# Attention inner loop: softmax normalisation moved ahead of the probability transpose, value product emitted directly in transposed layout

A Trainium2 kernel in raw Bass, reviewed for correctness before it was run.

## The reference

~~~python
import jax, jax.numpy as jnp
from jax import lax
import numpy as np
D_MODEL = 1024
BATCH = 1
SEQ = 1024
DEPTH = 1
HEAD_DIM = 64
N_ATTN_HEADS = 12
ATTN_WIDTH = N_ATTN_HEADS * HEAD_DIM
CONV_CHANNELS = D_MODEL // 4
MIX_WIDTH = ATTN_WIDTH + CONV_CHANNELS
IN_WIDTH = 3 * ATTN_WIDTH + 2 * CONV_CHANNELS
CONV_WIDTH = 31
DILATED_BRANCHES = ((128, 1), (512, 4), (2048, 16))
ATTN_BLOCK = 128
ROPE_THETA = 500000.0
ROPE_DIM = HEAD_DIM // 4
N_EXPERTS = 32
TOP_K = 4
D_FF = D_MODEL
SWIGLU_LIMIT = 7.0
SWIGLU_ALPHA = 1.702
MOE_BLOCK = 128
PLE_DIM = 256
NORM_EPS = 1e-6
kernel_name = "hymba_dilated_conformer_moe_ple_layer"
def rms_norm(x, g):
    xf = x.astype(jnp.float32)
    y = xf * lax.rsqrt(jnp.mean(xf * xf, axis=-1, keepdims=True) + NORM_EPS)
    return (y * g.astype(jnp.float32)).astype(x.dtype)
def layer_norm(x, g, b):
    xf = x.astype(jnp.float32)
    mu = jnp.mean(xf, axis=-1, keepdims=True)
    var = jnp.mean(jnp.square(xf - mu), axis=-1, keepdims=True)
    y = (xf - mu) * lax.rsqrt(var + NORM_EPS)
    return (y * g.astype(jnp.float32) + b.astype(jnp.float32)).astype(x.dtype)
def partial_rotary(t, positions):
    half = ROPE_DIM // 2
    inv_freq = ROPE_THETA ** (-jnp.arange(0, ROPE_DIM, 2, dtype=jnp.float32) / ROPE_DIM)
    ang = positions.astype(jnp.float32)[..., None] * inv_freq
    cos = jnp.cos(ang)[:, :, None, :]
    sin = jnp.sin(ang)[:, :, None, :]
    tr = t[..., :ROPE_DIM].astype(jnp.float32)
    t1, t2 = tr[..., :half], tr[..., half:]
    rot = jnp.concatenate([t1 * cos - t2 * sin, t2 * cos + t1 * sin], axis=-1)
    return jnp.concatenate([rot.astype(t.dtype), t[..., ROPE_DIM:]], axis=-1)
def banded_causal_attention(q, k, v, window):
    n, length, h, dh = q.shape
    blk = ATTN_BLOCK
    nb = -(-length // blk)
    pad = nb * blk - length
    if pad:
        cfg = ((0, 0), (0, pad), (0, 0), (0, 0))
        q, k, v = jnp.pad(q, cfg), jnp.pad(k, cfg), jnp.pad(v, cfg)
    qb = q.reshape(n, nb, blk, h, dh)
    kb = k.reshape(n, nb, blk, h, dh)
    vb = v.reshape(n, nb, blk, h, dh)
    zk = jnp.zeros_like(kb[:, :1])
    kk = jnp.concatenate([jnp.concatenate([zk, kb[:, :-1]], axis=1), kb], axis=2)
    vv = jnp.concatenate([jnp.concatenate([zk, vb[:, :-1]], axis=1), vb], axis=2)
    s = jnp.einsum('nbqhd,nbkhd->nbhqk', qb, kk, preferred_element_type=jnp.float32)
    s = s * (HEAD_DIM ** -0.5)
    qi = jnp.arange(blk)[:, None]
    kj = jnp.arange(2 * blk)[None, :]
    dist = qi + blk - kj
    bidx = jnp.arange(nb)[:, None, None]
    valid = (dist >= 0) & (dist <= window) & (bidx * blk + kj - blk >= 0)
    s = jnp.where(valid[None, :, None], s, -jnp.inf)
    m = jnp.max(s, axis=-1, keepdims=True)
    e = jnp.exp(s - m)
    den = jnp.sum(e, axis=-1, keepdims=True)
    o = jnp.einsum('nbhqk,nbkhd->nbqhd', (e / den).astype(v.dtype), vv,
                   preferred_element_type=jnp.float32)
    lse = (m + jnp.log(den))[..., 0]
    o = o.reshape(n, nb * blk, h, dh)[:, :length]
    lse = lse.transpose(0, 1, 3, 2).reshape(n, nb * blk, h)[:, :length]
    return o, lse
def dilated_attention(q, k, v):
    b, s, h, dh = q.shape
    outs, lses = [], []
    for window, dil in DILATED_BRANCHES:
        sub = s // dil
        def to_sub(t):
            return t.reshape(b, sub, dil, h, dh).transpose(0, 2, 1, 3, 4).reshape(b * dil, sub, h, dh)
        o, l = banded_causal_attention(to_sub(q), to_sub(k), to_sub(v), window // dil)
        outs.append(o.reshape(b, dil, sub, h, dh).transpose(0, 2, 1, 3, 4).reshape(b, s, h, dh))
        lses.append(l.reshape(b, dil, sub, h).transpose(0, 2, 1, 3).reshape(b, s, h))
    wts = jax.nn.softmax(jnp.stack(lses, axis=0), axis=0)
    return jnp.sum(wts[..., None] * jnp.stack(outs, axis=0), axis=0)
def conformer_conv(c, w_dw, b_dw, g_ln, b_ln):
    a, g = jnp.split(c, 2, axis=-1)
    glu = a * jax.nn.sigmoid(g)
    y = lax.conv_general_dilated(glu, w_dw, window_strides=(1,),
                                 padding=[(CONV_WIDTH - 1, 0)],
                                 dimension_numbers=('NWC', 'WIO', 'NWC'),
                                 feature_group_count=CONV_CHANNELS)
    y = y + b_dw
    y = layer_norm(y, g_ln, b_ln)
    return jax.nn.silu(y)
def moe_ffn(xt, w_router, b_router, w_gate_up, b_gate_up, w_down, b_down):
    t, d = xt.shape
    g = MOE_BLOCK
    logits = (xt @ w_router + b_router).astype(jnp.float32)
    top_val, top_idx = lax.top_k(logits, TOP_K)
    gates = jax.nn.softmax(top_val, axis=-1)
    flat_e = top_idx.reshape(-1)
    flat_tok = jnp.repeat(jnp.arange(t, dtype=jnp.int32), TOP_K)
    flat_g = gates.reshape(-1)
    order = jnp.argsort(flat_e)
    se, stok, sg = flat_e[order], flat_tok[order], flat_g[order]
    counts = jnp.bincount(flat_e, length=N_EXPERTS)
    padded = (counts + g - 1) // g * g
    start = jnp.cumsum(counts) - counts
    pend = jnp.cumsum(padded)
    pstart = pend - padded
    dest = pstart[se] + jnp.arange(t * TOP_K, dtype=jnp.int32) - start[se]
    cap = t * TOP_K + N_EXPERTS * g
    buf_tok = jnp.full((cap,), t, dtype=jnp.int32).at[dest].set(stok)
    buf_g = jnp.zeros((cap,), jnp.float32).at[dest].set(sg)
    n_blk = cap // g
    blk_e = jnp.minimum(jnp.searchsorted(pend, jnp.arange(n_blk) * g, side='right'), N_EXPERTS - 1)
    x_pad = jnp.concatenate([xt, jnp.zeros((1, d), xt.dtype)], axis=0)
    xb = x_pad[buf_tok].reshape(n_blk, g, d)
    def expert_rows(args):
        rows, e = args
        gu = rows @ w_gate_up[e] + b_gate_up[e]
        gate = jnp.minimum(gu[:, :D_FF], SWIGLU_LIMIT)
        up = jnp.clip(gu[:, D_FF:], -SWIGLU_LIMIT, SWIGLU_LIMIT)
        hid = (up + 1.0) * (gate * jax.nn.sigmoid(gate * SWIGLU_ALPHA))
        return hid @ w_down[e] + b_down[e]
    yb = lax.map(expert_rows, (xb, blk_e))
    y = jax.ops.segment_sum(yb.reshape(cap, d).astype(jnp.float32) * buf_g[:, None],
                            buf_tok, num_segments=t + 1)[:t]
    return y.astype(xt.dtype)
def setup_inputs(seed: int = 0) -> dict:
    key = jax.random.key(seed)
    ks = jax.random.split(key, 24)
    f32 = jnp.float32
    nrm = lambda k, shape, scale: jax.random.normal(k, shape, f32) * scale
    gain = lambda k, shape: 1.0 + 0.05 * jax.random.normal(k, shape, f32)
    x = jax.random.normal(ks[0], (BATCH, SEQ, D_MODEL), f32)
    p = jax.random.normal(ks[1], (DEPTH, BATCH, SEQ, PLE_DIM), f32)
    offsets = jax.random.randint(ks[2], (BATCH, 1), 0, 4096, dtype=jnp.int32)
    positions = offsets + jnp.arange(SEQ, dtype=jnp.int32)[None, :]
    return {
        "x": x,
        "p": p,
        "positions": positions,
        "g_mix_pre": gain(ks[3], (DEPTH, D_MODEL)),
        "w_in": nrm(ks[4], (DEPTH, D_MODEL, IN_WIDTH), D_MODEL ** -0.5),
        "w_dw": nrm(ks[5], (DEPTH, CONV_WIDTH, 1, CONV_CHANNELS), CONV_WIDTH ** -0.5),
        "b_dw": nrm(ks[6], (DEPTH, CONV_CHANNELS), 0.01),
        "g_conv_ln": gain(ks[7], (DEPTH, CONV_CHANNELS)),
        "b_conv_ln": nrm(ks[8], (DEPTH, CONV_CHANNELS), 0.01),
        "w_out": nrm(ks[9], (DEPTH, MIX_WIDTH, D_MODEL), MIX_WIDTH ** -0.5),
        "g_mix_post": gain(ks[10], (DEPTH, D_MODEL)),
        "g_ffn_pre": gain(ks[11], (DEPTH, D_MODEL)),
        "w_router": nrm(ks[12], (DEPTH, D_MODEL, N_EXPERTS), D_MODEL ** -0.5),
        "b_router": nrm(ks[13], (DEPTH, N_EXPERTS), 0.01),
        "w_gate_up": nrm(ks[14], (DEPTH, N_EXPERTS, D_MODEL, 2 * D_FF), D_MODEL ** -0.5),
        "b_gate_up": nrm(ks[15], (DEPTH, N_EXPERTS, 2 * D_FF), 0.01),
        "w_down": nrm(ks[16], (DEPTH, N_EXPERTS, D_FF, D_MODEL), D_FF ** -0.5),
        "b_down": nrm(ks[17], (DEPTH, N_EXPERTS, D_MODEL), 0.01),
        "g_ffn_post": gain(ks[18], (DEPTH, D_MODEL)),
        "w_ple": nrm(ks[19], (DEPTH, PLE_DIM, D_MODEL), PLE_DIM ** -0.5),
        "w_ple_gate": nrm(ks[20], (DEPTH, D_MODEL, D_MODEL), D_MODEL ** -0.5),
        "g_ple_post": gain(ks[21], (DEPTH, D_MODEL)),
    }
def reference(x, p, positions, g_mix_pre, w_in, w_dw, b_dw, g_conv_ln, b_conv_ln, w_out,
              g_mix_post, g_ffn_pre, w_router, b_router, w_gate_up, b_gate_up, w_down, b_down,
              g_ffn_post, w_ple, w_ple_gate, g_ple_post):
    b, s, d = x.shape
    h = x
    for i in range(DEPTH):
        u = rms_norm(h, g_mix_pre[i])
        proj = u @ w_in[i]
        q = proj[..., :ATTN_WIDTH].reshape(b, s, N_ATTN_HEADS, HEAD_DIM)
        k = proj[..., ATTN_WIDTH:2 * ATTN_WIDTH].reshape(b, s, N_ATTN_HEADS, HEAD_DIM)
        v = proj[..., 2 * ATTN_WIDTH:3 * ATTN_WIDTH].reshape(b, s, N_ATTN_HEADS, HEAD_DIM)
        c = proj[..., 3 * ATTN_WIDTH:]
        q = partial_rotary(q, positions)
        k = partial_rotary(k, positions)
        attn = dilated_attention(q, k, v).reshape(b, s, ATTN_WIDTH).astype(h.dtype)
        conv = conformer_conv(c, w_dw[i], b_dw[i], g_conv_ln[i], b_conv_ln[i])
        mix = jnp.concatenate([attn, conv.astype(h.dtype)], axis=-1) @ w_out[i]
        h = h + rms_norm(mix, g_mix_post[i])
        u = rms_norm(h, g_ffn_pre[i])
        ffn = moe_ffn(u.reshape(b * s, d), w_router[i], b_router[i], w_gate_up[i],
                      b_gate_up[i], w_down[i], b_down[i]).reshape(b, s, d)
        h = h + rms_norm(ffn, g_ffn_post[i])
        ple = (p[i] @ w_ple[i]) * jax.nn.sigmoid(h @ w_ple_gate[i])
        h = h + rms_norm(ple, g_ple_post[i])
    return h
_drawn_inputs = setup_inputs
def setup_inputs(seed=0):
    import zlib
    import numpy as np
    out = dict(_drawn_inputs(seed))
    spreads = {}
    factors = {'b_gate_up': 8.0, 'b_down': 8.0}
    for name, (base, spread) in spreads.items():
        noise = np.random.default_rng([zlib.crc32(name.encode()), seed]).standard_normal(out[name].shape)
        drawn = base * np.exp(spread * noise) if base else spread * noise
        out[name] = __import__('jax').numpy.asarray(drawn.astype(out[name].dtype))
    for name, factor in factors.items():
        out[name] = (out[name] * factor).astype(out[name].dtype)
    return out
~~~

## The kernel before

This version passed the check below.

Parts that the change does not touch are left out, as marked.

~~~python
from contextlib import ExitStack
import concourse.bass as bass
from concourse import mybir
P = 128
F32 = mybir.dt.float32
F32R = mybir.dt.float32r
I32 = mybir.dt.int32
U32 = mybir.dt.uint32
ALU = mybir.AluOpType
ACT = mybir.ActivationFunctionType
T = 1024
D = 1024
NT = T // P
KD = D // P
HEADS = 12
HD = 64
AW = HEADS * HD
PAIRS = HEADS // 2
CC = 256
TAPS = 31
TAPS_PER_PAIR = (TAPS - 1) // PAIRS
E = 32
TOPK = 4
DFF = 1024
PLE = 256
EPS = 1e-6
LIMIT = 7.0
ALPHA = 1.702
NEG = -1.0e30
BLK = 2 * P
MAX_ITEMS = E + T * TOPK // (BLK + 1)
MAX_BLOCKS = E + T * TOPK // P
PIECES = 12
RAW = 6
HI = 6
LO = 4
GROUP = 32
TWO_PI = 6.283185307179586
# ... lines 39 to 41 left out
ROUND = 1.5 * 2.0 ** 23
PI_IN = 3.1415925
# ... lines 44 to 49 left out
def layer(nc, x, p_in, positions, g_mix_pre, w_in, w_dw, b_dw, g_conv_ln, b_conv_ln, w_out, g_mix_post,
# ... lines 51 to 53 left out
    with outer:
        stack = [outer]
        def sb(name, shape, dt=F32):
            return stack[-1].enter_context(nc.sbuf_tensor(name, shape, dt))
        def sem(name):
            return outer.enter_context(nc.semaphore(name))
        bank = outer.enter_context(nc.psum_tensor("bank", [P, 8, 512], F32))
        def banks(b, n=1):
            return bank[:, b:b + n, :].rearrange("p b c -> p (b c)")
        h1_dram = nc.dram_tensor("h1_scratch", (T, D), F32, kind="Internal").ap()
        u2_dram = nc.dram_tensor("u2_scratch", (T, D), F32, kind="Internal").ap()
        list_dram = nc.dram_tensor("token_list", (E * T, 1), I32, kind="Internal").ap()
        y_dram = nc.dram_tensor("expert_rows", (MAX_BLOCKS * P, D), F32, kind="Internal").ap()
        bias_dram = nc.dram_tensor("bias_parts", (E, 2, 3 * D), F32, kind="Internal").ap()
        tab_dram = nc.dram_tensor("item_table", (P, 8), I32, kind="Internal").ap()
# ... lines 69 to 85 left out
        xall = sb("xall", [P, NT, D])
        mixT = xall
        uT = sb("uT", [P, KD, T])
        mid = ExitStack()
        pre.enter_context(mid)
        stack.append(mid)
        wq = sb("wq", [P, KD, P])
        wk = sb("wk", [P, KD, P])
        qraw = sb("qraw", [P, T])
        rotc = sb("rotc", [P, T])
        qsw = sb("qsw", [P, T])
        qT = [sb(f"qT{i}", [P, T]) for i in range(2)]
        kT = [sb(f"kT{i}", [P, T]) for i in range(2)]
        S = [sb(f"S{i}", [P, T]) for i in range(4)]
        PT = sb("PT", [P, 2, 2, 512])
        mlog = sb("mlog", [P, T])
        cosT = sb("cosT", [P, T])
        sinT = sb("sinT", [P, T])
        glu = sb("glu", [P, 2, TAPS - 1 + T])
        conv = sb("conv", [P, 2, T])
        o_sb = small[:, 0:2 * P].rearrange("p (i n) -> p i n", i=2)
        stat = small[:, 2 * P:2 * P + 64]
        gpre = small[:, 320:320 + KD]
        wdw = small[:, 336:336 + 2 * TAPS].rearrange("p (c k) -> p c k", c=2)
        cvec = small[:, 400:406].rearrange("p (k c) -> p k c", k=3)
        wconv = raw[:, 0:2].rearrange("p a b c -> p (a b c)").rearrange("p (k n) -> p k n", k=KD)
        V = raw[:, 0:3].rearrange("p a b c -> p (a b c)").rearrange("p (t n) -> p t n", t=NT)
        wv = xall[:, 0:PAIRS].rearrange("p a b -> p (a b)").rearrange("p (k n) -> p k n", k=KD)
        bias_all = raw[:, 3:6].rearrange("p a b c -> p (a b c)")[0:E, 0:3 * D]
        bias_top = raw[:, 3:6].rearrange("p a b c -> p (a b c)")[0:E, 3 * D:6 * D]
        stack.pop()
        mid.close()
        proj = ExitStack()
        pre.enter_context(proj)
        stack.append(proj)
        wout = uT[:, :, :]
# ... lines 122 to 138 left out
        M = sb("M", [P, E])
# ... lines 140 to 234 left out
        swap_in = sem("swap_in")
        cos_part = sem("cos_part")
        rot_step = sem("rot_step")
        qk_ready = sem("qk_ready")
        v_done = sem("v_done")
        v_ready = sem("v_ready")
        s_done = sem("s_done")
        mask_done = sem("mask_done")
        negmax = sem("negmax")
        exp_done = sem("exp_done")
        pt_done = sem("pt_done")
        pt_act = sem("pt_act")
        pt_dve = sem("pt_dve")
        pv_done = sem("pv_done")
        rden_done = sem("rden_done")
        o_ready = sem("o_ready")
        ot_done = sem("ot_done")
        mix_ready = sem("mix_ready")
        ln_dve = sem("ln_dve")
        ln_pe = sem("ln_pe")
        ln_act = sem("ln_act")
        stage2_end = sem("stage2_end")
        wout_in = sem("wout_in")
        vec3_in = sem("vec3_in")
        xr_in = [sem(f"xr_in{i}") for i in range(2)]
        stage_a = sem("stage_a")
        out_done = sem("out_done")
        a3 = sem("a3")
        d3 = sem("d3")
        u2t_done = sem("u2t_done")
        u2t_ready = sem("u2t_ready")
        logit_done = sem("logit_done")
# ... lines 267 to 323 left out
        EXPERT, ROW, TWO, NTWO, LIVE, BEFORE, START, YROW = range(8)
        ITEM_MAX = {EXPERT: E - 1, ROW: E * T - BLK, TWO: 1, NTWO: MAX_ITEMS, LIVE: 1, BEFORE: MAX_ITEMS,
# ... lines 326 to 334 left out
        TWO_STEP = 37
        TABLE_STEP = 43
        STEPS = PAIRS * NT
# ... lines 338 to 356 left out
        MEAN = {4 * NT + 6: 0, 4 * NT + 7: 1}
        VAR = {5 * NT + 1: 0, 5 * NT + 2: 1}
        SQUARES, ROOT, AFFINE, GATES, CONV_OUT = 5 * NT, 5 * NT + 3, 5 * NT + 4, 5 * NT + 5, 5 * NT + 6
        def col(v, n):
            return v.rearrange("(k p) -> p k", p=P)
        def expert_piece(sp, e, c, slot):
            dst = raw[:, slot]
            if c < 8:
                j, half = c // 2, c % 2
                rows = w_gate_up[0, bass.ds(e, 1), half * 512:half * 512 + 512, :].rearrange(
                    "e (k p) n -> p (e k) n", p=P)
                sp.dma_start(dst[:, :, 0:256], rows[:, :, j * 256:j * 256 + 256]).then_inc(raw_in[slot], 16)
                sp.dma_start(dst[:, :, 256:512],
                             rows[:, :, DFF + j * 256:DFF + j * 256 + 256]).then_inc(raw_in[slot], 16)
            else:
                r = c - 8
                rows = w_down[0, bass.ds(e, 1), r * 256:r * 256 + 256, :].rearrange(
                    "e (k p) n -> p (e k) n", p=P)
                sp.dma_start(dst.rearrange("p (k d) n -> p k (d n)", k=2), rows).then_inc(raw_in[slot], 16)
        def raw_value(n, c):
            first = 32
# ... lines 378 to 419 left out
        def experts_pe(pe):
# ... lines 421 to 434 left out
            def gate_bank_free(blocks, n, b, q, k, k1):
# ... lines 436 to 439 left out
                else:
                    pe.wait_ge(y_used[1][q], k1)
                    pe.wait_ge(gu_used[0], 4 * n)
            def bias_row(dst, q, b, kind):
                mm = pe.matmul(dst, one_r[:], bsp[:, q * 512:q * 512 + 512], start=True, stop=False)
                if b == 0 and q in (3, 5):
                    mm.then_inc(bias_used[kind], 1)
            def three(dst, stat_hi, stat_lo, b, kt, c, w, last):
                hi, lo = whi[:, c % HI, w], wlo[:, c % LO, w]
                pe.matmul(dst, stat_hi[:, b, kt], hi, start=False, stop=False)
# ... lines 450 to 517 left out
            items.run(body)
            pe.transpose(banks(7)[:, 0:P], ident, ident).then_inc(stage4_end, 1)
            pe.wait_ge(stage4_end, 4)
        def out_pe(pe):
# ... lines 522 to 543 left out
        def act_fin(act):
            act.activation(ysb[:, 0, 0:1], ysb[:, 0, 1:2], ACT.Copy).then_inc(stage4_end, 1)
            act.wait_ge(stage4_end, 4)
            def ffn_part(i, s):
# ... lines 548 to 553 left out
            def columns5(i, s):
                act.wait_ge(t5_done, 2 * i + s + 1)
                act.activation(h2T[:].rearrange("p k n -> p (k n)"), banks(0, 2), ACT.Copy).then_inc(t5_ready, 1)
                act.activation(pT[:].rearrange("p k n -> p (k n)"), banks(2)[:, 0:2 * P], ACT.Copy).then_inc(t5_ready, 1)
            def gates5(i, s):
                t = 2 * i + s
# ... lines 560 to 581 left out
        def experts_dve(dve):
# ... lines 583 to 593 left out
            def clamp(blocks, b, j, k):
# ... lines 595 to 597 left out
                dve.wait_ge(hid_ready[b], 4 * k + j)
                dve.tensor_scalar(gat[:, b], src[:, 0:256], LIMIT, None, ALU.min).then_inc(gat_ready[b], 1)
                dve.tensor_scalar(upc[:, b], src[:, 256:512], LIMIT, -LIMIT, ALU.min, ALU.max).then_inc(gu_used[b], 1)
            def gated(b, j, k):
# ... lines 602 to 655 left out
        def out_dve(dve):
# ... lines 657 to 659 left out
            def ffn_part(i, s, following=True):
# ... lines 661 to 664 left out
                gt = gate[:, bass.ds(t, 1)].rearrange("p t k -> p (t k)")
                dve.tensor_scalar(ffn[:], yg[s][:, 0], gt[:, 0:1], None, ALU.mult).then_inc(ffn_dve, 1)
                dve.wait_ge(ffn_dve, n.up())
                for k in range(1, TOPK):
# ... lines 669 to 720 left out
        def _(sp):
# ... lines 722 to 730 left out
            def swap(g, m):
# ... lines 732 to 734 left out
                for r in (0, HD):
                    sp.dma_start(qsw[r:r + half], qraw[r + half:r + 2 * half]).then_inc(swap_in, 16)
                    sp.dma_start(qsw[r + half:r + 2 * half], qraw[r:r + half]).then_inc(swap_in, 16)
            load_q(0)
            load_k(0)
# ... lines 740 to 765 left out
            for c in range(3, RAW):
                expert_piece(sp, 0, c, c)
            sp.wait_ge(pv_done, STEPS)
            for c in range(3):
                expert_piece(sp, 0, c, c)
            sp.wait_ge(stage2_end, 4)
            sp.dma_start(wr[:], w_router[0].rearrange("(k p) n -> p k n", p=P)).then_inc(vec3_in, 16)
            sp.dma_start(br[:], b_router[0].partition_broadcast(P)).then_inc(vec3_in, 16)
# ... lines 774 to 857 left out
        def _(pool):
            pool.memset(zeros[:], 0.0).then_inc(zeros_set, 1)
            pool.memset(ones[:], 1.0).then_inc(ones_set, 1)
            pool.memset(glu[:, :, 0:TAPS - 1], 0.0).then_inc(glu_pad, 1)
            pool.memset(qsw[:], 0.0).then_inc(swap_zero, 1)
            pool.dma_start(gpre, col(g_mix_pre[0], KD), allow_slow_non_contiguous=True).then_inc(vec_in, 16)
            pool.dma_start(qT[0][:].bitcast(I32), positions[0].partition_broadcast(P)).then_inc(vec_in, 16)
            for k, v in enumerate((b_dw, g_conv_ln, b_conv_ln)):
                pool.dma_start(cvec[:, k], col(v[0], 2), allow_slow_non_contiguous=True).then_inc(taps_in, 16)
            for c in range(2):
                pool.dma_start(wdw[:, c], w_dw[0, :, 0, c * P:c * P + P].rearrange("k p -> p k"),
                               allow_slow_non_contiguous=True).then_inc(taps_in, 16)
            pool.wait_ge(trig_ready, 2)
            for g in range(PAIRS):
                for m in range(2):
                    pool.wait_ge(raw_ready, group(g, 2 * m + 1) + 1)
                    pool.wait_ge(qk_ready, 2 * g + m)
                    pool.tensor_tensor(rotc[:], qraw[:], cosT[:], ALU.mult).then_inc(cos_part, 1)
            pool.wait_ge(mix_ready, STEPS)
            pool.memset(o_sb[:, 0, 0:1], 0.0).then_inc(stage2_end, 1)
            pool.wait_ge(stage2_end, 4)
            pool.memset(zero_i[:], 0).then_inc(zero_set, 1)
            pool.wait_ge(list_zero, 16)
            with pool.Fori(0, NT) as t:
                hold(pool, d3, D3 * t + D3)
                for k in range(TOPK):
                    pool.indirect_dma_start(out=list_dram, out_offset=bass.IndirectOffsetOnAxis(
                        ap=row_i[:, k:k + 1], axis=0), in_=tid_i[:], in_offset=None).then_inc(ids_out, 16)
            pool.wait_ge(ids_out, 16 * TOPK * NT)
            pool.memset(zero_i[:, 0:1], 0).then_inc(stage3_end, 1)
            pool.wait_ge(stage3_end, 4)
            pool.wait_ge(tab_in, 16)
            for s in range(2):
                pool.wait_ge(u2_out[s], 16 * NT // 2)
            def fetch_rows(n, b, k):
# ... lines 893 to 895 left out
                hold(pool, ids_in[b], 16 * k + 16)
                pool.indirect_dma_start(out=xg[:, b], out_offset=None, in_=u2_dram,
                                        in_offset=bass.IndirectOffsetOnAxis(ap=ids[:, b:b + 1], axis=0)
                                        ).then_inc(xg_in[b], 16)
# ... lines 900 to 914 left out
        def _(pe):
# ... lines 916 to 957 left out
            def scores(s):
                g, i = s // NT, s % NT
                if i == 0:
                    pe.wait_ge(qk_ready, 2 * g + 2)
                for c in range(part(i)):
                    n = width(i, c)
                    if c == 0 and s > 0:
                        pe.wait_ge(mask_done, 2 * chunk(s - 1, 0) + 2)
                    elif c == 1 and (i > 4 or g > 0):
                        pe.wait_ge(mask_done, 2 * chunk(s - 1 if i > 4 else s - 5, 1) + 2)
                    for h in range(2):
                        r = slice(h * HD, h * HD + HD)
                        mm = pe.matmul(banks(2 * c + h)[:, 0:n], qT[g % 2][r, i * P:i * P + P],
                                       kT[g % 2][r, c * 512:c * 512 + n], start=True, stop=True)
                    mm.then_inc(s_done, 1)
            def turn_probs(s, c, h):
                i = s % NT
                pe.wait_ge(exp_done, 2 * s + h + 1)
                if c == 1:
                    pe.wait_ge(pt_act, 2 * s + h + 1)
                elif s > 0 and part((s - 1) % NT) == 2:
                    pe.wait_ge(pt_dve, 2 * late(s - 1) + h + 1)
                elif s > 0:
                    pe.wait_ge(pt_act, 2 * (s - 1) + h + 1)
                for k in range(width(i, c) // P):
                    mm = pe.transpose(banks(4 + h)[:, k * P:k * P + P],
                                      S[2 * (s % 2) + h][:, c * 512 + k * P:c * 512 + k * P + P], ident)
                mm.then_inc(pt_done, 1)
            def values(s):
                g, i = s // NT, s % NT
                if s >= 1:
                    pe.wait_ge(mix_ready, s)
                for h in range(2):
                    dst = banks(6)[:, i % 2 * P + h * HD:i % 2 * P + h * HD + HD]
                    pe.wait_ge(pt_act, 2 * s + h + 1)
                    for k in range(i + 1):
                        if k == 4:
                            pe.wait_ge(pt_dve, 2 * late(s) + h + 1)
                        mm = pe.matmul(dst, PT[:, k // 4, h, k % 4 * P:k % 4 * P + P],
                                       V[:, k, g * P + h * HD:g * P + h * HD + HD], start=(k == 0), stop=(k == i))
                mm.then_inc(pv_done, 1)
            def turn_out(s):
                i = s % NT
                pe.wait_ge(o_ready, s + 1)
                pe.transpose(banks(6)[:, 256 + i % 2 * P:256 + i % 2 * P + P], o_sb[:, i % 2], ident).then_inc(ot_done, 1)
            def fill(s, k0, k1):
                what = proj_part(s)
                if what is None:
                    return
                pair, j = what
                base = s % 2 * 4
                if base + k0 == 0:
                    pe.wait_ge(raw_ready, group(pair, j))
                qk_part(pair, j, 7, base + k0, base + k1)
            def conv_mean(half):
                pe.wait_ge(conv_step, 2 * TAPS)
                pe.wait_ge(raw_ready, 4 * PAIRS)
                if half == 1:
                    pe.wait_ge(ln_dve, 2)
                for c in range(2):
                    mm = pe.matmul(banks(7), ones[:], conv[:, c, half * 512:half * 512 + 512], start=(c == 0), stop=(c == 1))
                mm.then_inc(ln_pe, 1)
            def conv_var(half):
                pe.wait_ge(ln_act, 2)
                pe.wait_ge(ln_dve, 4 + half)
                for c in range(2):
                    mm = pe.matmul(banks(7), ones[:], glu[:, c, half * 512:half * 512 + 512], start=(c == 0), stop=(c == 1))
                mm.then_inc(ln_pe, 1)
            pe.wait_ge(v_ready, NT)
            scores(0)
            qk_part(1, 0, 7, 0, KD)
            for s in range(STEPS):
                i = s % NT
                if i < NT - 1:
                    scores(s + 1)
                fill(s, 0, 2)
                if s > 0:
                    turn_out(s - 1)
                for h in range(2):
                    turn_probs(s, 0, h)
                fill(s, 2, 3)
                if part(i) == 2:
                    for h in range(2):
                        turn_probs(s, 1, h)
                if part(i) == 2:
                    values(s)
                    fill(s, 3, 4)
                else:
                    fill(s, 3, 4)
                    values(s)
                if s in MEAN:
                    conv_mean(MEAN[s])
                if s in VAR:
                    conv_var(VAR[s])
                if i == NT - 1 and s + 1 < STEPS:
                    scores(s + 1)
            turn_out(STEPS - 1)
            pe.wait_ge(mix_ready, STEPS)
            pe.wait_ge(ln_dve, 13)
            pe.transpose(banks(7)[:, 0:P], ident, ident).then_inc(stage2_end, 1)
            pe.wait_ge(stage2_end, 4)
            pe.wait_ge(wout_in, 16)
            pe.wait_ge(vec3_in, 64)
            def out_proj(i, s):
                t = 2 * i + s
                pe.wait_ge(stage_a, t + 1)
                if not (isinstance(i, int) and i == 0):
                    pe.wait_ge(d3, D3 * (t - 2) + 3)
                for half in range(2):
                    for k in range(KD):
                        mm = pe.matmul(banks(2 * s + half), mixS[s][:, k], wout[:, k, half * 512:half * 512 + 512],
                                       start=(k == 0), stop=(k == KD - 1))
                mm.then_inc(out_done, 1)
            def route(i, s):
                t = 2 * i + s
                pe.wait_ge(d3, D3 * t + 7)
                for k in range(KD):
                    mm = pe.transpose(banks(4, 2)[:, k * P:k * P + P], u2[s][:, k * P:k * P + P], ident)
                mm.then_inc(u2t_done, 1)
                pe.wait_ge(u2t_ready, t + 1)
# ... lines 1078 to 1095 left out
            pe.matmul(banks(1)[:, 0:1], tri, item[:, TWO:TWO + 1], start=True, stop=True).then_inc(n2_done, 1)
            pe.transpose(banks(7)[:, 0:P], ident, ident).then_inc(stage3_end, 1)
            pe.wait_ge(stage3_end, 4)
            pe.wait_ge(tab_in, 16)
# ... lines 1100 to 1102 left out
        def _(act):
            def square_x(t):
# ... lines 1105 to 1107 left out
                act.activation(PT[:, t % 2].rearrange("p h n -> p (h n)"), xall[:, t], ACT.Square,
                               accum_out=stat[:, t:t + 1]).then_inc(x_stat, 1)
            def scale_x(t):
                act.wait_ge(x_var, 2 * t + 2)
                act.activation(stat[:, 8 + t:9 + t], stat[:, 16 + t:17 + t], ACT.Sqrt).then_inc(x_rstd, 1)
                if t % 2 == 0:
                    act.wait_ge(x_rstd, t + 1)
                    if t >= 4:
                        act.wait_ge(xt_done, t - 3)
                    act.activation(S[t % 4][:], xall[:, t], ACT.Copy, scale=stat[:, 8 + t:9 + t]).then_inc(xn_even, 1)
            square_x(0)
            for t in range(NT):
# ... lines 1120 to 1122 left out
            for c in range(2):
                act.wait_ge(cproj_done, c + 1)
                act.activation(PT[:, c].rearrange("p h n -> p (h n)"), banks(4 * c + 2, 2), ACT.Sigmoid).then_inc(sig_ready, 1)
            act.wait_ge(angle_step, 16)
            act.activation(sinT[:], sinT[:], ACT.Sin).then_inc(trig_ready, 1)
            act.activation(cosT[:], cosT[:], ACT.Sin).then_inc(trig_ready, 1)
            def qk_raw(pair, j, bank_no):
# ... lines 1130 to 1132 left out
                act.activation(qraw[:, half * 512:half * 512 + 512], banks(bank_no), ACT.Copy,
                               scale=HD ** -0.5 if j < 2 else 1.0).then_inc(raw_ready, 1)
            for j in range(4):
                qk_raw(0, j, j)
            for t in range(NT):
                act.wait_ge(v_done, t + 1)
                act.activation(V[:, t], banks(4 + 2 * (t % 2), 2)[:, 0:AW], ACT.Copy).then_inc(v_ready, 1)
                if t == 3:
                    act.wait_ge(bias_raw_in, 48)
                    act.activation(bias_top.bitcast(F32R), bias_all, ACT.Copy).then_inc(bias_hi, 1)
            def exp(s):
                n = (s % NT + 1) * P
                for h in range(2):
                    b = 2 * (s % 2) + h
                    act.wait_ge(negmax, 2 * s + h + 1)
                    act.activation(S[b][:, 0:n], S[b][:, 0:n], ACT.Exp, bias=stat[:, 32 + b:33 + b],
                                   accum_out=stat[:, 36 + b:37 + b]).then_inc(exp_done, 1)
            def probs(s):
                i = s % NT
                n = width(i, 0)
                for h in range(2):
                    act.wait_ge(pt_done, 2 * chunk(s, 0) + h + 1)
                    act.activation(PT[:, 0, h, 0:n], banks(4 + h)[:, 0:n], ACT.Copy).then_inc(pt_act, 1)
            def mix(s):
                g, i = s // NT, s % NT
                act.wait_ge(ot_done, s + 1)
                act.activation(mixT[:, g, i * P:i * P + P], banks(6)[:, 256 + i % 2 * P:256 + i % 2 * P + P],
                               ACT.Copy).then_inc(mix_ready, 1)
            exp(0)
            qk_raw(1, 0, 7)
            act.wait_ge(zeros_set, 1)
            reps = MAX_BLOCKS * D // 256
            act.dma_start(y_dram.rearrange("(p r) (c n) -> p (r c) n", p=P, n=256),
                          zeros[:].unsqueeze(1).to_broadcast([P, reps, 256])).then_inc(rows_zero, 16)
            for s in range(STEPS):
                if s > 0:
                    mix(s - 1)
                probs(s)
                if s % NT < NT - 1:
                    exp(s + 1)
                if s % 2 == 1 and proj_part(s) is not None:
                    qk_raw(*proj_part(s), 7)
                if s % NT == NT - 1 and s + 1 < STEPS:
                    exp(s + 1)
                if s == SQUARES:
# ... lines 1178 to 1188 left out
            act.wait_ge(ln_act, 5)
            act.activation(stat[:, 52:53], stat[:, 32:33], ACT.Copy).then_inc(stage2_end, 1)
            act.wait_ge(stage2_end, 4)
            def stage_mix(i, s):
                t = 2 * i + s
                if not (isinstance(i, int) and i == 0):
                    act.wait_ge(out_done, t - 1)
                act.activation(mixS[s][:], mixT[:, :, bass.ds(t * P, P)], ACT.Copy).then_inc(stage_a, 1)
            def norms(i, s):
                t = 2 * i + s
# ... lines 1199 to 1208 left out
                act.wait_ge(u2t_done, t + 1)
                act.activation(u2T[:].rearrange("p k n -> p (k n)"), banks(4, 2), ACT.Copy).then_inc(u2t_ready, 1)
            stage_mix(0, 0)
            stage_mix(0, 1)
# ... lines 1213 to 1221 left out
            act.wait_ge(e3, TABLE_STEP)
            act.activation(junk3[:, 0:1], junk3[:, 1:2], ACT.Copy).then_inc(stage3_end, 1)
            act.wait_ge(stage3_end, 4)
            act.wait_ge(tab_in, 16)
            act.wait_ge(rows_zero, 16)
            def split_hi(n, c):
                act.wait_ge(raw_in[c % RAW], raw_value(n, c))
                act.activation(whi[:, c % HI], raw[:, c % RAW], ACT.Copy).then_inc(hi_ready, 1)
            def columns(b, k):
                act.wait_ge(xt4_done[b], k + 1)
                act.activation(xhi[:, b].rearrange("p k n -> p (k n)"), banks(4, 2), ACT.Copy).then_inc(xhi_ready[b], 1)
            def sigmoid(b, j, k):
                act.wait_ge(gat_ready[b], 4 * k + j + 1)
                act.activation(sig[:, b], gat[:, b], ACT.Sigmoid, scale=ALPHA).then_inc(sig_done[b], 1)
            def hidden(b, j, k):
                act.wait_ge(ht_done[b], 4 * k + j + 1)
                act.activation(hhi[:, b, 2 * j:2 * j + 2].rearrange("p k n -> p (k n)"), banks(6 + b)[:, 0:256],
                               ACT.Copy).then_inc(hhi_ready[b], 1)
            def rows_out(n, row, b, d, k):
                if b == 0 and d == 1:
# ... lines 1242 to 1246 left out
                if d == 0:
                    act.wait_ge(y_out[b], 16 * k)
                act.activation(ysb[:, b, d * 512:d * 512 + 512], down_bank(b, d), ACT.Copy).then_inc(y_used[b][d], 1)
                if d == 1:
                    act.wait_ge(y_used[b][1], k + 1)
# ... lines 1252 to 1300 left out
        def _(dve):
            dve.wait_ge(cst_in, 16)
            dve.wait_ge(vec_in, 32)
            def stat_x(t):
                dve.wait_ge(x_stat, t + 1)
                dve.tensor_scalar(stat[:, 24 + t:25 + t], stat[:, t:t + 1], 1.0 / D, EPS, ALU.mult, ALU.add).then_inc(x_var, 1)
                dve.wait_ge(x_var, 2 * t + 1)
                dve.reciprocal(stat[:, 16 + t:17 + t], stat[:, 24 + t:25 + t]).then_inc(x_var, 1)
            def scale_x(t):
                dve.wait_ge(x_rstd, t + 1)
                if t >= 4:
                    dve.wait_ge(xt_done, t - 3)
                dve.tensor_scalar(S[t % 4][:], xall[:, t], stat[:, 8 + t:9 + t], None, ALU.mult).then_inc(xn_odd, 1)
            def columns_x(t):
                dve.wait_ge(xt_done, t + 1)
                dve.tensor_tensor(uT[:, :, t * P:t * P + P],
                                  banks(2 * (t % 4), 2).rearrange("p (k n) -> p k n", k=KD),
                                  gpre.unsqueeze(2).to_broadcast([P, KD, P]), ALU.mult).then_inc(ut_ready, 1)
            for t in range(NT):
                stat_x(t)
# ... lines 1321 to 1329 left out
            dve.wait_ge(angle_step, a.up())
            dve.tensor_scalar(ang[:], posf[:], freq, None, ALU.mult).then_inc(angle_step, 1)
            dve.wait_ge(angle_step, a.up())
            for turn, dst in ((0.0, rs), (0.25, rc)):
# ... lines 1334 to 1345 left out
                dve.wait_ge(angle_step, a.up())
                dve.tensor_scalar(dst[:], dst[:], turn * TWO_PI, PI_IN, ALU.add, ALU.min).then_inc(angle_step, 1)
                dve.wait_ge(angle_step, a.up())
            dve.tensor_scalar(rs[:], rs[:], -PI_IN, None, ALU.max).then_inc(angle_step, 1)
            dve.tensor_scalar(rc[:], rc[:], -PI_IN, None, ALU.max).then_inc(angle_step, 1)
            dve.tensor_reduce(stat[:, 56:57], rotm, mybir.AxisListType.X, ALU.add).then_inc(sign_set, 1)
            dve.wait_ge(glu_pad, 1)
            dve.wait_ge(taps_in, 80)
# ... lines 1354 to 1366 left out
            def rotate(g, m):
                dst = (qT, kT)[m][g % 2]
                dve.wait_ge(swap_in, 64 * (2 * g + m + 1))
                dve.tensor_tensor(dst[:], qsw[:], sinT[:], ALU.mult).then_inc(rot_step, 1)
                dve.wait_ge(rot_step, 2 * g + m + 1)
                dve.wait_ge(cos_part, 2 * g + m + 1)
                dve.tensor_tensor(dst[:], dst[:], rotc[:], ALU.add).then_inc(qk_ready, 1)
            for j in range(TAPS - 1):
                tap(j)
                if j == 2:
                    dve.wait_ge(trig_ready, 1)
                    dve.wait_ge(sign_set, 1)
                    dve.tensor_scalar(sinT[:], sinT[:], stat[:, 56:57], -1.0, ALU.mult, ALU.mult).then_inc(sign_set, 1)
                if j == 6:
                    dve.wait_ge(sign_set, 2)
# ... lines 1382 to 1387 left out
            def mask_max(s):
                i = s % NT
                n = (i + 1) * P
                for c in range(part(i)):
                    w = width(i, c)
                    for h in range(2):
# ... lines 1394 to 1397 left out
                        else:
                            hold(dve, ut_ready, NT)
                        mx = stat[:, 40 + 4 * (s % 2) + 2 * c + h:41 + 4 * (s % 2) + 2 * c + h]
                        dve.tensor_tensor_reduce(out=S[b][:, c * 512:c * 512 + w], in0=banks(2 * c + h)[:, 0:w],
                                                 in1=mlog[:, T - n + c * 512:T - n + c * 512 + w], scale=1.0, scalar=NEG,
                                                 op0=ALU.add, op1=ALU.max, accum_out=mx).then_inc(mask_done, 1)
                for h in range(2):
                    b = 2 * (s % 2) + h
                    m0 = 40 + 4 * (s % 2) + h
                    dve.wait_ge(mask_done, 2 * chunk(s, part(i) - 1) + h + 1)
                    if part(i) == 1:
                        dve.tensor_scalar(stat[:, 32 + b:33 + b], stat[:, m0:m0 + 1], -1.0, None, ALU.mult).then_inc(negmax, 1)
                    else:
                        dve.tensor_scalar(stat[:, 32 + b:33 + b], stat[:, m0:m0 + 1], stat[:, m0 + 2:m0 + 3], -1.0,
                                          ALU.max, ALU.mult).then_inc(negmax, 1)
            def probs(s):
                i = s % NT
                n = width(i, 1)
                for h in range(2):
                    dve.wait_ge(pt_done, 2 * chunk(s, 1) + h + 1)
                    dve.tensor_copy(PT[:, 1, h, 0:n], banks(4 + h)[:, 0:n]).then_inc(pt_dve, 1)
            def output(s):
                i = s % NT
                b = 2 * (s % 2)
                dve.wait_ge(exp_done, 2 * s + 2)
                dve.reciprocal(stat[:, 48 + b:50 + b], stat[:, 36 + b:38 + b]).then_inc(rden_done, 1)
                dve.wait_ge(rden_done, s + 1)
                dve.wait_ge(pv_done, s + 1)
                if s >= 2:
                    dve.wait_ge(ot_done, s - 1)
                dve.tensor_tensor(o_sb[:, i % 2].rearrange("p (h d) -> p h d", h=2),
                                  banks(6)[:, i % 2 * P:i % 2 * P + P].rearrange("p (h d) -> p h d", h=2),
                                  stat[:, 48 + b:50 + b].unsqueeze(2).to_broadcast([P, 2, HD]),
                                  ALU.mult).then_inc(o_ready, 1)
            mask_max(0)
            for s in range(STEPS):
                i, g = s % NT, s // NT
                if i < NT - 1:
                    mask_max(s + 1)
                if part(i) == 2:
                    probs(s)
                output(s)
                if i == NT - 1 and s + 1 < STEPS:
                    mask_max(s + 1)
                if i in (2, 6) and g + 1 < PAIRS:
                    rotate(g + 1, i // 4)
                if s in MEAN:
                    half = MEAN[s]
                    dve.wait_ge(ln_pe, half + 1)
                    for c in range(2):
                        src = conv[:, c, half * 512:half * 512 + 512]
                        dve.scalar_tensor_tensor(out=src, in0=banks(7), scalar=-1.0 / CC, in1=src,
                                                 op0=ALU.mult, op1=ALU.add).then_inc(ln_dve, 1)
                if s in VAR:
                    half = VAR[s]
                    dve.wait_ge(ln_pe, half + 3)
                    dve.tensor_scalar(rotc[:, half * 512:half * 512 + 512], banks(7), 1.0 / CC, EPS,
                                      ALU.mult, ALU.add).then_inc(ln_dve, 1)
                    if half == 1:
                        dve.wait_ge(ln_dve, 6)
# ... lines 1458 to 1465 left out
                if s == CONV_OUT:
                    for c in range(2):
                        dve.wait_ge(ln_act, 4 + c)
                        dve.tensor_tensor(mixT[:, PAIRS + c], conv[:, c], glu[:, c, 0:T], ALU.mult).then_inc(ln_dve, 1)
            dve.wait_ge(ln_dve, 13)
            dve.wait_ge(mix_ready, STEPS)
            dve.tensor_copy(stat[:, 50:51], stat[:, 48:49]).then_inc(stage2_end, 1)
            dve.wait_ge(stage2_end, 4)
            dve.wait_ge(vec3_in, 64)
            dve.memset(Macc[:], 0.0).then_inc(e3, 1)
            e = Count()
            dve.wait_ge(e3, e.up())
            def tile3(i, s):
# ... lines 1479 to 1513 left out
                for k in range(TOPK):
                    dve.tensor_scalar(hot[:, k], iota_e, topf[:, k:k + 1], None, ALU.is_equal).then_inc(d3, 1)
                dve.wait_ge(d3, n.up(TOPK))
                dve.tensor_tensor(junk32[:, 0:2], hot[:, 0:2], hot[:, 2:4], ALU.add).then_inc(d3, 1)
# ... lines 1518 to 1542 left out
                dve.wait_ge(d3, n.up())
                dve.tensor_scalar(tid_f[:], tid_f[:], float(P), None, ALU.add).then_inc(d3, 1)
                assert n.up() is not None and n.n == D3, n.n
            dve.tensor_copy(tid_f[:], pidx).then_inc(e3, 1)
# ... lines 1547 to 1619 left out
_INS = ['x', 'p', 'positions', 'g_mix_pre', 'w_in', 'w_dw', 'b_dw', 'g_conv_ln', 'b_conv_ln', 'w_out', 'g_mix_post',
        'g_ffn_pre', 'w_router', 'b_router', 'w_gate_up', 'b_gate_up', 'w_down', 'b_down', 'g_ffn_post', 'w_ple',
        'w_ple_gate', 'g_ple_post']
_BRANCHES = ((128, 1), (512, 4), (2048, 16))
_ROPE_THETA, _ROPE_DIM = 500000.0, HD // 4
# ... lines 1625 to 1643 left out
def kernel(**inputs):
# ... lines 1645 to 1650 left out
    def give(name, a):
        arrays[f"in_{name}_dram"] = a
        args.append(nc.dram_tensor(f"in_{name}_dram", a.shape, _mybir.dt.from_np(a.dtype), kind="ExternalInput").ap())
# ... lines 1654 to 1657 left out
    args.append(nc.dram_tensor("out_0_dram", (1, T, D), _mybir.dt.float32, kind="ExternalOutput").ap())
# ... lines 1659 to 1662 left out
~~~

## The change

The value product should land in PSUM already transposed, head dimensions on partitions and queries on columns, so that the extra TensorE transpose of each output block, its SBUF staging tile and two semaphores go away. Since the softmax denominator is per query, it can no longer be a per-partition scale after the product. The Vector engine therefore multiplies the exponentials in `S` by the reciprocal row sum in place, one step ahead, before TensorE transposes them. The two heads of a pair write the two partition halves of bank 6, and the Scalar engine copies the whole block straight into `mixT`.

~~~diff
--- before.py
+++ after.py
@@ -102,9 +102,8 @@
         cosT = sb("cosT", [P, T])
         sinT = sb("sinT", [P, T])
         glu = sb("glu", [P, 2, TAPS - 1 + T])
         conv = sb("conv", [P, 2, T])
-        o_sb = small[:, 0:2 * P].rearrange("p (i n) -> p i n", i=2)
         stat = small[:, 2 * P:2 * P + 64]
         gpre = small[:, 320:320 + KD]
         wdw = small[:, 336:336 + 2 * TAPS].rearrange("p (c k) -> p c k", c=2)
         cvec = small[:, 400:406].rearrange("p (k c) -> p k c", k=3)
@@ -246,10 +245,9 @@
         pt_act = sem("pt_act")
         pt_dve = sem("pt_dve")
         pv_done = sem("pv_done")
         rden_done = sem("rden_done")
-        o_ready = sem("o_ready")
-        ot_done = sem("ot_done")
+        norm_done = sem("norm_done")
         mix_ready = sem("mix_ready")
         ln_dve = sem("ln_dve")
         ln_pe = sem("ln_pe")
         ln_act = sem("ln_act")
@@ -873,9 +871,9 @@
                     pool.wait_ge(raw_ready, group(g, 2 * m + 1) + 1)
                     pool.wait_ge(qk_ready, 2 * g + m)
                     pool.tensor_tensor(rotc[:], qraw[:], cosT[:], ALU.mult).then_inc(cos_part, 1)
             pool.wait_ge(mix_ready, STEPS)
-            pool.memset(o_sb[:, 0, 0:1], 0.0).then_inc(stage2_end, 1)
+            pool.memset(qsw[:, 0:1], 0.0).then_inc(stage2_end, 1)
             pool.wait_ge(stage2_end, 4)
             pool.memset(zero_i[:], 0).then_inc(zero_set, 1)
             pool.wait_ge(list_zero, 16)
             with pool.Fori(0, NT) as t:
@@ -971,9 +969,9 @@
                                        kT[g % 2][r, c * 512:c * 512 + n], start=True, stop=True)
                     mm.then_inc(s_done, 1)
             def turn_probs(s, c, h):
                 i = s % NT
-                pe.wait_ge(exp_done, 2 * s + h + 1)
+                pe.wait_ge(norm_done, 2 * s + h + 1)
                 if c == 1:
                     pe.wait_ge(pt_act, 2 * s + h + 1)
                 elif s > 0 and part((s - 1) % NT) == 2:
                     pe.wait_ge(pt_dve, 2 * late(s - 1) + h + 1)
@@ -987,20 +985,16 @@
                 g, i = s // NT, s % NT
                 if s >= 1:
                     pe.wait_ge(mix_ready, s)
                 for h in range(2):
-                    dst = banks(6)[:, i % 2 * P + h * HD:i % 2 * P + h * HD + HD]
                     pe.wait_ge(pt_act, 2 * s + h + 1)
-                    for k in range(i + 1):
+                for k in range(i + 1):
+                    for h in range(2):
                         if k == 4:
                             pe.wait_ge(pt_dve, 2 * late(s) + h + 1)
-                        mm = pe.matmul(dst, PT[:, k // 4, h, k % 4 * P:k % 4 * P + P],
-                                       V[:, k, g * P + h * HD:g * P + h * HD + HD], start=(k == 0), stop=(k == i))
+                        mm = pe.matmul(banks(6)[h * HD:h * HD + HD, 0:P], V[:, k, g * P + h * HD:g * P + h * HD + HD],
+                                       PT[:, k // 4, h, k % 4 * P:k % 4 * P + P], start=(k == 0), stop=(k == i))
                 mm.then_inc(pv_done, 1)
-            def turn_out(s):
-                i = s % NT
-                pe.wait_ge(o_ready, s + 1)
-                pe.transpose(banks(6)[:, 256 + i % 2 * P:256 + i % 2 * P + P], o_sb[:, i % 2], ident).then_inc(ot_done, 1)
             def fill(s, k0, k1):
                 what = proj_part(s)
                 if what is None:
                     return
@@ -1030,10 +1024,8 @@
                 i = s % NT
                 if i < NT - 1:
                     scores(s + 1)
                 fill(s, 0, 2)
-                if s > 0:
-                    turn_out(s - 1)
                 for h in range(2):
                     turn_probs(s, 0, h)
                 fill(s, 2, 3)
                 if part(i) == 2:
@@ -1050,9 +1042,8 @@
                 if s in VAR:
                     conv_var(VAR[s])
                 if i == NT - 1 and s + 1 < STEPS:
                     scores(s + 1)
-            turn_out(STEPS - 1)
             pe.wait_ge(mix_ready, STEPS)
             pe.wait_ge(ln_dve, 13)
             pe.transpose(banks(7)[:, 0:P], ident, ident).then_inc(stage2_end, 1)
             pe.wait_ge(stage2_end, 4)
@@ -1154,11 +1145,10 @@
                     act.wait_ge(pt_done, 2 * chunk(s, 0) + h + 1)
                     act.activation(PT[:, 0, h, 0:n], banks(4 + h)[:, 0:n], ACT.Copy).then_inc(pt_act, 1)
             def mix(s):
                 g, i = s // NT, s % NT
-                act.wait_ge(ot_done, s + 1)
-                act.activation(mixT[:, g, i * P:i * P + P], banks(6)[:, 256 + i % 2 * P:256 + i % 2 * P + P],
-                               ACT.Copy).then_inc(mix_ready, 1)
+                act.wait_ge(pv_done, s + 1)
+                act.activation(mixT[:, g, i * P:i * P + P], banks(6)[:, 0:P], ACT.Copy).then_inc(mix_ready, 1)
             exp(0)
             qk_raw(1, 0, 7)
             act.wait_ge(zeros_set, 1)
             reps = MAX_BLOCKS * D // 256
@@ -1415,31 +1405,29 @@
                 n = width(i, 1)
                 for h in range(2):
                     dve.wait_ge(pt_done, 2 * chunk(s, 1) + h + 1)
                     dve.tensor_copy(PT[:, 1, h, 0:n], banks(4 + h)[:, 0:n]).then_inc(pt_dve, 1)
-            def output(s):
-                i = s % NT
+            def normalise(s):
                 b = 2 * (s % 2)
+                n = (s % NT + 1) * P
                 dve.wait_ge(exp_done, 2 * s + 2)
                 dve.reciprocal(stat[:, 48 + b:50 + b], stat[:, 36 + b:38 + b]).then_inc(rden_done, 1)
                 dve.wait_ge(rden_done, s + 1)
-                dve.wait_ge(pv_done, s + 1)
-                if s >= 2:
-                    dve.wait_ge(ot_done, s - 1)
-                dve.tensor_tensor(o_sb[:, i % 2].rearrange("p (h d) -> p h d", h=2),
-                                  banks(6)[:, i % 2 * P:i % 2 * P + P].rearrange("p (h d) -> p h d", h=2),
-                                  stat[:, 48 + b:50 + b].unsqueeze(2).to_broadcast([P, 2, HD]),
-                                  ALU.mult).then_inc(o_ready, 1)
+                for h in range(2):
+                    dve.tensor_scalar(S[b + h][:, 0:n], S[b + h][:, 0:n], stat[:, 48 + b + h:49 + b + h], None,
+                                      ALU.mult).then_inc(norm_done, 1)
             mask_max(0)
+            normalise(0)
             for s in range(STEPS):
                 i, g = s % NT, s // NT
                 if i < NT - 1:
                     mask_max(s + 1)
                 if part(i) == 2:
                     probs(s)
-                output(s)
                 if i == NT - 1 and s + 1 < STEPS:
                     mask_max(s + 1)
+                if s + 1 < STEPS:
+                    normalise(s + 1)
                 if i in (2, 6) and g + 1 < PAIRS:
                     rotate(g + 1, i // 4)
                 if s in MEAN:
                     half = MEAN[s]
~~~

## The check

The check is the build for the chip, then a run in the instruction-level simulator with its race detector on. The run must end, and the outputs must be finite and agree with the reference within bounds. The ways it can end:

A. it passes
B. a data race: two accesses to the same memory (SBUF, PSUM or DRAM) that nothing orders, a PSUM bank conflict among them
C. a semaphore race: a wait that different increments can meet, or an increment or clear that is not ordered with a wait and can change what the wait sees
D. deadlock or hang: instructions wait on each other for ever, whether the build finds the cycle, the simulator stops, or the run times out
E. NaN or inf turns up in an output or on the way
F. wrong values: finite, but they differ from the reference by more than the check allows
G. a read of memory that was never written or still holds another tile's data, or an access out of bounds
H. the build refuses the kernel: no space, an operand or instruction that the hardware rules do not allow, or a check of the builder such as low-precision accumulation
I. the chip stops the program with an error

## The review, before the run

**PSUM bank 6 accumulation (most doubtful).** The k loop is now outside the h loop, so two groups are open in one bank. Head 0 writes partitions 0–63 and head 1 writes 64–127 of columns 0:128. Both use `start=(k == 0)`. The Trainium skill, "PSUM — Partial Sum Buffer", says a start clears written-bits per bank and per 32-partition quadrant written, so head 1's start touches quadrants 2–3 only. Head 0's partial sum keeps its bits. Had both heads shared partitions, the interleaving would have lost the k=0 term.

**Operand shapes.** The stationary operand is V, [128 keys, 64], and the moving operand is PT, [128 keys, 128 queries]. The output is [64, 128] at partition 0 or 64, a legal column tile. All shown operands are plain fp32, and `scores` already relies on an inferred tile position on the row side. The result row is h*64+d, the same layout the removed transpose gave. `mix` reads 128 partitions, all written.

**Reuse of bank 6.** It is now single-buffered. `values(s)` waits `mix_ready >= s`, so `mix(s-1)` has read it. `mix(s)` waits `pv_done >= s+1`, raised by the last matmul (h=1, k=i); TensorE completes in order, which covers head 0.

**S tiles.** The chain is mask_max, exp, normalise, transpose.
- Normalise waits `exp_done >= 2*s+2`.
- `turn_probs` waits `norm_done >= 2*s+h+1`. `norm_done` rises by 2 per step from DVE alone, and normalise runs once for each of steps 0..47.
- `mask_max(s+2)` reuses the tile. It consumes `scores(s+2)`, issued on PE after `turn_probs(s)`, so the read is finished.

**PT.** Removing `output` removes DVE's own `pv_done` wait.
- For PT[:,1], DVE `probs(s+1)` waits `pt_done` of chunk 1. That transpose waits `pt_act` of step s+1. ACT raises it after `mix(s)`, which waited `pv_done >= s+1`. The write-after-read order therefore survives.
- For PT[:,0], ACT runs `mix(s)` before `probs(s+1)`.

**stat columns.**
- Reciprocal to scalar operand is guarded by `rden_done >= s+1`.
- Columns 36..39 are rewritten by `exp(s+2)`, which needs negmax from `mask_max(s+2)`, after normalise(s) in DVE order.
- Columns 48..51 are rewritten by normalise(s+2), which waits for `exp(s+2)`. ACT issues that after `mix(s)`, hence after PE consumed the step-s products.
- Columns 32..35 are rewritten only after normalise(s) saw both exps of step s.

**Deadlock, s=0.** mask_max(0) leads to exp(0), normalise(0), and PE scores(1) then turn_probs(0). ACT probs(0) then exp(1), with mask_max(1) already fed by scores(1). normalise(1) then follows.

**Deadlock, s=7.** DVE runs probs(7), mask_max(8), normalise(8). PE runs values(7) before scores(8), and ACT runs probs(7) before exp(8). `scores(8)` needs rotate(1,1), done in DVE iteration 6.

**Deadlock, layer-norm steps.** At s=39, conv_mean(1) precedes scores(40) on PE but needs only `ln_dve >= 2` from iteration 38. At s=41 and 42, normalise(s+1) needs exp(s+1), which ACT issues before that iteration's layer-norm tail. No cycle.

**End of stage.** Normalise(47) now sits in DVE iteration 46, so `mix_ready >= 48` no longer proves that DVE finished CONV_OUT. PE and DVE wait `ln_dve >= 13` themselves, and `stage2_end` needs all four engines. Pool's new dummy write to `qsw[:, 0:1]` follows the last rotate (s=38), which precedes normalise(47) and so `mix_ready` 48. The stage-3 loads shown are issued after SP waits `stage2_end >= 4`.

**Numerics and initialisation.** Normalise covers columns 0:n with n=(i+1)*128, exactly what exp wrote and the transposes read. Scaling e by 1/den before the product follows the reference. Everything stays fp32, and each row has an unmasked diagonal.

Least trust: the interleaved starts in `values`.

A 87%, B 4%, C 1%, D 2%, E 1%, F 2%, G 1%, H 2%, I 0%.

Forecast: A.

## The result

The version passed the check. It also gave the right result on a Trainium2 chip.

## Why

The check passed and the chip gave the right result. No earlier try and no run with a part left out is shown, so the slips below are reasoned from the code and marked not run.

**Two open groups in bank 6.** The loop is now `for k in range(i + 1):` outside `for h in range(2):`, with `start=(k == 0)` for each head. From i = 1 on, head 1's start comes between head 0's k = 0 and k = 1 matmuls.

The Trainium skill, "PSUM — Partial Sum Buffer", says a start clears written-bits over the bank, but only in the 32-partition quadrants that the matmul writes. The output is `banks(6)[h * HD:h * HD + HD, 0:P]` with HD = 64. Head 0 therefore owns quadrants 0 and 1, and head 1 owns quadrants 2 and 3.

The old layout put both heads on the same 128 partitions in different columns. It was safe because head 0 finished before head 1 started. Swapping the loops while keeping that layout would have let head 1's start clear head 0's bits, and head 0's k = 1 matmul would have overwritten its k = 0 term (not run).

**One buffer instead of two in bank 6.** `values(s)` waits `pe.wait_ge(mix_ready, s)`, so `mix(s-1)` has read the bank. `mix(s)` waits `act.wait_ge(pv_done, s + 1)`, raised by the last matmul of the step. If the wait in `mix(s)` were looser by one step, a ScalarE read could stand beside a TensorE write of the same bank (not run). `values(s)` is also held by `pt_act`, which ACT raises for step s only after `mix(s-1)`.

**In-place scaling of `S`.** `turn_probs` now waits `pe.wait_ge(norm_done, 2 * s + h + 1)`, and `normalise` raises `norm_done` twice per step in head order. Keeping the old wait on `exp_done` would have left the transposes unordered against the Vector engine's write (not run). The tile is next written by `mask_max(s+2)`, whose scores TensorE issues after `turn_probs(s)`.

**Where `normalise` stands.** `normalise(0)` comes before the loop and `normalise(s + 1)` comes after `probs(s)` and after either `mask_max(s + 1)`. Two other positions would hang (neither run).
- If `normalise(s)` stood where `output(s)` was, DVE would reach `probs(s)` first at s = 4. There it waits for `pt_done`, whose transposes wait for a `norm_done` that DVE raises only later.
- If `normalise(s + 1)` stood before the group-boundary `mask_max(s + 1)`, then at s = 7 DVE would wait for `exp_done` to reach 18. `exp(8)` needs `negmax` from a `mask_max(8)` later on the same engine.

**`PT` without DVE's `pv_done` wait.** The `pt_done` that DVE `probs(s)` awaits belongs to transposes that stand after `values(s-1)` on TensorE, so the earlier reads of `PT[:, 1]` are over. For `PT[:, 0]`, ACT runs `mix(s-1)` before `probs(s)`.

**Scalar operand.** `dve.wait_ge(rden_done, s + 1)` stands between the reciprocal and the scaling that reads it.

**Stage end.** The scaling for step 47 happens in DVE trip 46, ahead of `CONV_OUT` in that trip. `mix_ready` at 48 still shows that DVE is past `CONV_OUT`, because `values(47)` waits for the `pt_dve` that `probs(47)` raises in trip 47. PE and DVE also wait `ln_dve` for 13, and all four engines meet at `stage2_end`. In the lines shown, Pool's new write target `qsw` was last read in `rotate` at s = 38.

**Not settled.** The bodies of `part`, `width`, `late` and `chunk`, and lines 1394 to 1397 in the inner loop of `mask_max`, are left out. Nothing shown measures whether the change saves time.

## On a chip

A simulator pass alone leaves open whether silicon clears written-bits by quadrant, as the interleaved starts need, and whether the column tile at partition 64 behaves as the layout assumes. The first rests on the PSUM skill page's trn2 measurements, the second on its tensor-engine page; the reported chip run came out right for this kernel.

## The review in hindsight

The forecast was right, and the deciding step was its first: "Head 0's partial sum keeps its bits." It set the partition ranges 0–63 and 64–127 against a clear that acts per quadrant, and named the case that would have failed, both heads on the same partitions.

The deadlock walk was also done at step 0, the group boundary at s = 7, and the layer-norm steps. The statement that `mix_ready` at 48 no longer covers `CONV_OUT` was wrong: `values(47)` waits for `pt_dve` from `probs(47)`, which stands in DVE trip 47, after `CONV_OUT` at 46. The other waits it named, `ln_dve >= 13` and `stage2_end`, are in the code, so its conclusion stands.

One argument is roundabout. For stat columns 48..51 it goes through ACT and PE ("hence after PE consumed the step-s products"), although the reader is DVE's own scaling. The conclusion holds, because those products needed `norm_done` of step s. Likewise `PT[:, 1]` follows directly from TensorE's program order, without the detour through `mix`.

## What to carry to other kernels

When accumulation groups are interleaved in one PSUM bank, list the 32-partition quadrants each group writes; on trn2 a start issued while another group is still accumulating spares that group's bits only if the quadrants are disjoint, and disjoint columns are not enough. When a step moves from after a product to before it, look for every ordering that the old place gave for free: buffer reuse, end-of-stage waits, and the position of the new wait in its own engine's program. Walk the first trip and each trip where the loop order changes with real counts.
